# A change to a kernel

A Trainium2 kernel in raw Bass. Each change is traced through the code before it is run; then its result is given, and at the end why.

## The inputs

From the reference program:

~~~python
D_MODEL = 1024
BATCH = 1
SEQ = 256
DEPTH = 2
HEAD_DIM = 64
N_MIX_HEADS = D_MODEL // HEAD_DIM
A_Q_HEADS = N_MIX_HEADS // 2
A_KV_HEADS = 2
B_Q_HEADS = N_MIX_HEADS - A_Q_HEADS
B_KV_HEADS = 2
MIX_WIDTH = (A_Q_HEADS + B_Q_HEADS) * HEAD_DIM
QA_W = A_Q_HEADS * HEAD_DIM
KVA_W = A_KV_HEADS * HEAD_DIM
QB_W = B_Q_HEADS * HEAD_DIM
KVB_W = B_KV_HEADS * HEAD_DIM
IN_WIDTH = QA_W + 2 * KVA_W + QB_W + 2 * KVB_W
SPLITS = [QA_W, QA_W + KVA_W, QA_W + 2 * KVA_W, QA_W + 2 * KVA_W + QB_W,
          QA_W + 2 * KVA_W + QB_W + KVB_W]
BLOCK = 128
WINDOW = 128
GRID_W = 64
ROPE_THETA = 10000.0
ROPE_FREQS = HEAD_DIM // 4
PEER_HEADS = 8
PEER_NKEYS = 128
PEER_EXPERTS = PEER_NKEYS * PEER_NKEYS
PEER_DKEY = 256
PEER_TOPK = 16
PEER_CHUNK = 128
DEEPNORM_ALPHA = (2.0 * DEPTH) ** 0.25
DEEPNORM_BETA = (8.0 * DEPTH) ** -0.25
LN_EPS = 1e-5
RMS_EPS = 1e-6
NEG_INF = -1e30
DEPTH_2 = 1
CTX_LEN = 256
H_RET = 4
RET_DK = 128
RET_DV = 128
RET_W = H_RET * RET_DV
H_GDN = 4
def setup_inputs(seed=0):
    out = dict(first_inputs(seed))
    for name, value in second_inputs(seed + 1).items():
        if name != "x":
            out[name + "_2"] = value
    return out
def setup_inputs(seed=0):
    import zlib
    import numpy as np
    out = dict(_drawn_inputs(seed))
    spreads = {}
    factors = {'qn_g': 5.567,
     'kn_g': 4.302,
     'sink': 8.0,
     'gn_a_g': 3.649,
     'gn_b_g': 3.804,
     'norm_mix_post_2': 4.389,
     'norm_ffn_post_2': 6.248,
     'ret_gn_w_2': 5.081,
     'gdn_norm_w_2': 3.755}
    for name, (base, spread) in spreads.items():
        noise = np.random.default_rng([zlib.crc32(name.encode()), seed]).standard_normal(out[name].shape)
        drawn = base * np.exp(spread * noise) if base else spread * noise
        out[name] = jnp.asarray(drawn.astype(out[name].dtype))
    for name, factor in factors.items():
        out[name] = (out[name] * factor).astype(out[name].dtype)
    return out
~~~

## The kernel

This version passes the check below. Parts that the changes do not touch are left out, as marked.

~~~python
import concourse.bass as bass
from concourse import mybir
from contextlib import ExitStack
from itertools import chain
P = 128
ALU = mybir.AluOpType
ACT = mybir.ActivationFunctionType
F32 = mybir.dt.float32
U32 = mybir.dt.uint32
AX = mybir.AxisListType.X
T, D, NC_ = 256, 1024, 2
LAYERS = 2
# ... lines 13 to 34 left out
        self.e, self.sem, self.at, self.n, self.seen = e, sem, at, 0, {}
    def wait_ge(self, sem, value):
        if value and self.seen.get(sem.num, 0) < value:
            self.seen[sem.num] = value
            self.e.wait_ge(sem, value)
# ... lines 40 to 46 left out
class Vector(Engine):
    def tt(self, o, a, b, op, *names, chain=True):
        if chain:
            self.wait_ge(self.sem, self.n)
        self.done(self.e.tensor_tensor(o, a, b, op), *names)
    def ts(self, o, a, s1, s2, op0, op1, *names, chain=True):
        if chain:
            self.wait_ge(self.sem, self.n)
        if op1 is None:
            self.done(self.e.tensor_scalar(o, a, s1, None, op0), *names)
        else:
            self.done(self.e.tensor_scalar(o, a, s1, s2, op0, op1), *names)
    def stt(self, o, a, s, b, op0, op1, *names, chain=True):
        if chain:
            self.wait_ge(self.sem, self.n)
        self.done(self.e.scalar_tensor_tensor(out=o, in0=a, scalar=s, in1=b, op0=op0, op1=op1), *names)
    def red(self, o, a, *names, op=ALU.add):
        self.wait_ge(self.sem, self.n)
        self.done(self.e.tensor_reduce(o, a, AX, op), *names)
    def cp(self, o, a, *names):
        self.wait_ge(self.sem, self.n)
        self.done(self.e.tensor_copy(o, a), *names)
# ... lines 69 to 84 left out
class Scalar(Engine):
    def act(self, o, a, f, *names, chain=True, **k):
        if chain:
            self.wait_ge(self.sem, self.n)
        self.done(self.e.activation(o, a, f, **k), *names)
    def cp(self, o, a, *names):
        self.act(o, a, ACT.Copy, *names)
class Gpsimd(Engine):
    def tt(self, o, a, b, op, *names):
        self.wait_ge(self.sem, self.n)
        self.done(self.e.tensor_tensor(o, a, b, op), *names)
# ... lines 96 to 111 left out
def bc(a, axis, n):
    u = a.unsqueeze(axis)
    s = list(u.shape)
    s[axis] = n
    return u.to_broadcast(s)
def heads(a, n):
    return a.rearrange("p (h x) -> p h x", h=n)
# ... lines 119 to 126 left out
def run(*gens):
    for _ in together(*gens):
        pass
# ... lines 130 to 146 left out
    def __init__(self, x, ar, o, t, rows, convs, convs2=()):
        def v(name, n, form, **k):
            return ar(o[name], 1024 * n).rearrange(form, **k)
        self.x, self.tag, self.ar, self.t = x, "x" if x else "ctx", ar, t
# ... lines 151 to 192 left out
def build(nc, d, out):
    import numpy as np
    ctx = ExitStack()
    with ctx:
# ... lines 197 to 214 left out
        hT_sb = sb("hT", 2048)
# ... lines 216 to 218 left out
        small = sb("small", 1000)
# ... lines 220 to 224 left out
        def tile_of(*name):
            return banks[where.get(name, 0)]
        h = h_sb[:, :].rearrange("p (c n) -> p c n", c=2)
        hT = hT_sb[:, :].rearrange("p (k t) -> p k t", k=8)
        def C(name):
            o, n = CONST_AT[name]
            return cst[:, o:o + n]
        ident = C("ident")
        small_at = [0]
        def sm(n):
            o = small_at[0]
            small_at[0] += n
            assert small_at[0] <= 1000
            return small[:, o:o + n]
        def ar(o, n):
            assert o + n <= ARENA
            return arena[:, o:o + n]
        def R(i, k):
            return ring[:, i * 1024:(i + k) * 1024]
        smalls = {n: sm(d[n].shape[1]) for n in ("qn_g", "kn_g", "sink", "a_log", "dt_bias", "ret_decay",
                                                  "b_mod", "cvec", "conv", "norm_cols")}
        asm = {n: sm(k) for n, k in (("ss", 16), ("rs", 16), ("s8", 8))}
        for i in range(2):
            asm |= {f"{n}{i}": sm(k) for n, k in (("ms", 16), ("mr", 16))}
        st = {n: sm(8) for n in ("sum", "ss", "rs")}
        sc8 = {n: sm(8) for n in ("e1", "e2", "ea", "css", "crs", "css2", "crs2")}
        gsm = [[sm(4) for _ in range(3)] for _ in range(2)]
        la = sm(16).rearrange("p (c n) -> p c n", c=2)
        be = sm(16).rearrange("p (c n) -> p c n", c=2)
        dec, cd, dcol = sm(8), sm(8), sm(8)
        modT, cmT = sm(48), sm(16)
        gsx, gsc, gs2 = sm(8), sm(8), sm(8)
        t16, cs = sm(16), sm(16)
# ... lines 258 to 260 left out
        at = Counts()
# ... lines 262 to 266 left out
        ctx_tiles = [R(i, 1)[:, 512 * j:512 * j + 512] for i in (0, 1, 2, 3, 16, 17, 18, 19) for j in range(2)]
# ... lines 268 to 286 left out
        def tensor_program(pe):
# ... lines 288 to 329 left out
            def attention(l):
                proj = ar(0, 3072).rearrange("p (c n) -> p c n", c=2)
                qkT = ar(3072, 5120).rearrange("p (i t) -> p i t", i=20)
                mix = ar(16384, 2048).rearrange("p (c n) -> p c n", c=2)
                rot = ar(18432, 1280).rearrange("p (c n) -> p c n", c=2)
                for c in range(2):
                    pe.wait_ge(*at("h", 2 * l, c))
                    for k0 in (0, 4):
                        b = fresh("hT", 2 * l, c, k0)
                        turn4(b, lambda k: h[:, c, k * P:(k + 1) * P], k0, "hT", 2 * l, c, k0)
                for i in range(3):
                    pe.wait_ge(*at("loaded", "w_in", l, i))
                    for c in range(2):
                        b = fresh("proj", l, i, c)
                        for k0 in (0, 4):
                            pe.wait_ge(*at("out", "hT", 2 * l, c, k0))
                        for k in range(8):
                            t = pe.mm(b[:, :], hT[:, k, c * P:(c + 1) * P], R(4 * i, 4)[:, k * 512:(k + 1) * 512],
# ... lines 348 to 357 stand in the diff
                        else:
                            pe.wait_ge(*at("out", "proj", l, 1, c))
                            pe.wait_ge(*at("out", "proj", l, 2, c))
                        for j in range(m):
                            q = i + j
# ... lines 363 to 371 stand in the diff
                            for cc in range(2):
                                pe.wait_ge(*at("out", "qk", l, br * 10 + i, cc))
                        for hd in (2 * k, 2 * k + 1):
# ... lines 375 to 387 stand in the diff
                    for hd in range(8):
                        g = hd // 4
                        for s in range(2):
# ... lines 391 to 404 stand in the diff
                        pe.wait_ge(*at("loaded", "w_o", l, i))
                        b = fresh("wo", l, c, i)
                        for k in range(8):
                            t = pe.mm(b[:, :], hT[:, k, c * P:(c + 1) * P], R(12 + 4 * i, 4)[:, k * 512:(k + 1) * 512],
# ... lines 409 to 412 left out
            def peer(l, background):
                qT = ar(14720, 4096).rearrange("p (m t) -> p m t", m=16)
                keys = R(12, 2)
                s = 2 * l + 1
                def turned_rows(c):
                    pe.wait_ge(*at("h", s, c))
                    for k0 in (0, 4):
                        b = fresh("hT", s, c, k0)
                        turn4(b, lambda k: h[:, c, k * P:(k + 1) * P], k0, "hT", s, c, k0)
                def queries(i, c):
                    b = fresh("q", l, i, c)
                    pe.wait_ge(*at("loaded", "wq", l, i))
                    for k0 in (0, 4):
                        pe.wait_ge(*at("out", "hT", s, c, k0))
                    for m in range(4):
                        for k in range(8):
                            t = pe.mm(b[:, m * P:(m + 1) * P], R(WQ_AT[i], 4)[:, k * 512 + m * P:k * 512 + (m + 1) * P],
                                      hT[:, k, c * P:(c + 1) * P], k == 0, k == 7)
# ... lines 431 to 433 left out
                def scores(c, hf):
                    for j in (2 * hf, 2 * hf + 1):
                        b = fresh("s", l, c, j)
                        pe.wait_ge(*at("loaded", "keys", l))
                        pe.wait_ge(*at("out", "q", l, j, c))
                        for m in range(4):
                            hp = 4 * j + m
                            t = pe.mm(b[:, m * P:(m + 1) * P], qT[:, hp, c * P:(c + 1) * P], keys[:, hp * P:(hp + 1) * P])
                        pe.done(t, ("ps", "s", l, c, j))
                    pe.tell(("used", "keys", l))
                def weighted_sum(n, two):
# ... lines 445 to 447 left out
                        t = pe.mm(two[x][:, :], diagonals[n % 2], landing(n)[:, D + 512 * x:D + 512 * x + 512],
                                  k == 0, k == 127)
# ... lines 450 to 460 stand in the diff
                        two = [fresh("acc", l, n // 128, x, among=SUMS[n // 128]) for x in range(2)]
                    weighted_sum(n, two)
# ... lines 463 to 465 left out
            def modulation(i0, i1):
# ... lines 467 to 472 left out
                for i in range(i0, i1):
                    if i > i0:
# ... lines 475 to 527 left out
            def gdn_chunk(s, dr, c, TT, among):
# ... lines 529 to 575 left out
                S = S4[:, 2 + dr, :]
# ... lines 577 to 587 left out
            def ret_chunk(s, dr, c, kd, qe, among):
                S = S4[:, dr, :]
# ... lines 590 to 622 left out
            def context_states():
                s = ctx_side
                def lane(dr):
                    TT, kd = ctx_lanes[dr]
                    for c in ((0, 1) if dr == 0 else (1, 0)):
                        yield from gdn_chunk(s, dr, c, TT, LATE)
                        yield from ret_chunk(s, dr, c, kd, None, LATE)
# ... lines 630 to 684 left out
            def moe():
# ... lines 686 to 754 left out
                def experts(wave, steps, first_load, more):
# ... lines 756 to 778 left out
                    def down(s):
# ... lines 780 to 783 left out
                        pe.wait_ge(*at("out", "hT", wave, s))
# ... lines 785 to 826 left out
        def vector_program(v):
            def take(o, *name):
                v.wait_ge(*at("ps", *name))
                v.cp(o, tile_of(*name)[:, :], ("out", *name))
            def take_kt(dst, tag, c, k0):
                v.wait_ge(*at("ps", *tag, c, k0))
                v.cp(dst[:, k0:k0 + 4, c * P:(c + 1) * P],
                     tile_of(*tag, c, k0)[:, :].rearrange("p (k t) -> p k t", k=4), ("out", *tag, c, k0))
# ... lines 835 to 857 left out
            def layer_norm_parts(s, chunks, g, b, names):
                sums, q, r = st["sum"], st["ss"], st["rs"]
                for c in chunks:
                    v.red(sums[:, c:c + 1], h[:, c, :])
# ... lines 862 to 869 left out
                v.ts(r[:, part], q[:, part], 1.0 / D, 1e-5, ALU.mult, ALU.add, ("var", s, chunks[0]))
                yield
                v.wait_ge(*at("rstd", s, chunks[0]))
                for c in chunks:
                    v.wait_ge(*at("loaded", *names[0]))
                    v.stt(h[:, c, :], h[:, c, :], r[:, c:c + 1], g, ALU.mult, ALU.mult)
# ... lines 876 to 879 left out
            def attention(l):
                proj = ar(0, 3072).rearrange("p (c n) -> p c n", c=2)
# ... lines 882 to 901 stand in the diff
                         bc(smalls["qn_g"][:, l * 64:(l + 1) * 64], 1, 8), ALU.mult)
                    v.tt(heads(x[:, 512:640], 2), heads(x[:, 512:640], 2),
                         bc(smalls["kn_g"][:, l * 64:(l + 1) * 64], 1, 2), ALU.mult, ("normed", l, c))
# ... lines 905 to 907 left out
                    tv = tmp[:, 0:320].rearrange("p (h a f) -> p h a f", h=10, a=2)
                    cc = bc(cos[:, c * 32:(c + 1) * 32].rearrange("p (a f) -> p a f", a=2), 1, 10)
                    sn = bc(sin[:, c * 32:(c + 1) * 32].rearrange("p (a f) -> p a f", a=2), 1, 10)
                    x1, x2 = xv[:, :, :, 0, :], xv[:, :, :, 1, :]
                    v.tt(rv[:, :, :, 0, :], x1, cc, ALU.mult)
                    v.tt(tv, x2, sn, ALU.mult)
# ... lines 914 to 978 stand in the diff
                        v.wait_ge(*at("ps", "wo", l, c, i))
                        v.stt(x, x, ALPHA, tile_of("wo", l, c, i)[:, :], ALU.mult, ALU.add, ("out", "wo", l, c, i))
                    layer_norm(2 * l + 1, (c,), R(1, 1), R(2, 1), (("ln1", l, 0), ("ln1", l, 1)))
# ... lines 982 to 992 left out
            def peer(l, background):
                SC2, OH = ar(4096, 1024), ar(5120, 1024)
                vv, iif = ar(8224, 128), ar(8352, 128)
                tv, f1, f2, x1, x2 = (ar(8480 + 64 * i, 64) for i in range(5))
# ... lines 997 to 1003 stand in the diff
                    for j in (2 * hf, 2 * hf + 1):
                        v.wait_ge(*at("out", "s", l, c, j))
                    yield from topk(8, P, vv, ii, sc, SC2)
                    v.cp(iif, ii)
                    v4 = vv.rearrange("p (h s k) -> p h s k", h=4, s=2)
                    i4 = iif.rearrange("p (h s k) -> p h s k", h=4, s=2)
                    cand = sc.rearrange("p (h a b) -> p h a b", h=4, a=16)
                    v.tt(cand, bc(v4[:, :, 0, :], 3, 16), bc(v4[:, :, 1, :], 2, 16), ALU.add)
                    yield
                    yield from topk(4, 256, tv, pos, sc, SC2)
                    v.ts(pu, pos, 4, None, ALU.logical_shift_right, None)
                    v.cp(f1, pu)
                    v.ts(pu, pos, 15, None, ALU.bitwise_and, None)
                    v.cp(f2, pu)
                    g, t3 = gs[:, 64 * q:64 * q + 64], heads(tv, 4)
                    v.tt(heads(g, 4), t3, t3[:, :, 0:1].to_broadcast([P, 4, 16]), ALU.subtract, ("g", l, q))
# ... lines 1020 to 1022 left out
                    for side, pf, ee in ((0, f1, x1), (1, f2, x2)):
                        v.tt(o3, bc(C("iota16"), 1, 64), bc(pf, 2, 16), ALU.is_equal)
# ... lines 1025 to 1030 left out
                    v.ts(x1, x1, float(l * NEXP), None, ALU.add, None)
                    v.cp(idx_u[:, 64 * q:64 * q + 64], x1, ("idx", l, q))
                    yield
                def weights(q):
                    g = gs[:, 64 * q:64 * q + 64]
                    v.wait_ge(*at("exp g", l, q))
                    v.red(s8[:, 0:4], heads(g, 4))
                    v.recip(s8[:, 0:4], s8[:, 0:4])
                    v.tt(heads(g, 4), heads(g, 4), bc(s8[:, 0:4], 2, 16), ALU.mult, ("weights", l, q))
                def dots(n):
# ... lines 1041 to 1043 left out
                    v.done(v.e.tensor_tensor_reduce(
                        out=row, in0=row, in1=h[:, n // 128, :], scale=1.0, scalar=0.0, op0=ALU.mult, op1=ALU.add,
                        accum_out=aa[:, n:n + 1]), ("dots", l, n))
                def finish(c):
                    for i in range(2):
                        x = h[:, c, i * 512:(i + 1) * 512]
                        v.wait_ge(*at("ps", "acc", l, c, i))
                        v.stt(x, x, ALPHA, tile_of("acc", l, c, i)[:, :], ALU.mult, ALU.add, ("out", "acc", l, c, i))
                    yield from layer_norm_parts(2 * l + 2, (c,), R(14, 1), R(15, 1), (("ln2", l, 0), ("ln2", l, 1)))
# ... lines 1053 to 1063 stand in the diff
                            pieces = route(q + 1)
                        if k in range(2, 2 + 2 * ROUTE_PIECES, 2):
                            next(pieces, None)
                        if k == WEIGHTS_AT:
                            weights(q + 1)
# ... lines 1069 to 1076 left out
            def modulation(i0, i1):
                yield
                yield
                for i in range(i0, i1):
# ... lines 1081 to 1099 left out
            def rms(tag, xn, src, ss, rs, *ready):
# ... lines 1101 to 1103 left out
                v.wait_ge(*at(tag, "rstd"))
# ... lines 1105 to 1108 left out
            def row_features(s):
# ... lines 1110 to 1117 left out
                for name, X, XT in (("Rk", s.Rk, s.RkT), ("Rq", s.Rq, s.RqT)):
                    for c in range(2):
# ... lines 1120 to 1124 left out
                        v.wait_ge(*at("rope cross", name, c))
# ... lines 1126 to 1140 left out
            def conv_features(s, kinds, at_, lane):
                cw = smalls["conv"].rearrange("p (j f) -> p j f", j=3)
                raw, cv, scr2 = s.T(at_, 2), s.T(at_ + 2, 2), s.T(at_ + 4, 1)
                ss, rs = sc8["css" + lane][:, 0:4], sc8["crs" + lane][:, 0:4]
                rw = raw.rearrange("p (m t) -> p m t", m=4)
                cvv = cv.rearrange("p (m t) -> p m t", m=4)
                for a, name, area, f0 in kinds:
# ... lines 1148 to 1163 left out
                    for c in range(2):
# ... lines 1165 to 1167 left out
                        if a != 1:
# ... lines 1169 to 1171 left out
                            v.wait_ge(*at(s.tag, name, "rstd", c))
# ... lines 1173 to 1187 left out
            def gdn_chunk(s, dr, c, TT, smalls3):
# ... lines 1189 to 1218 left out
                v.wait_ge(*at(*g, "exps"))
# ... lines 1220 to 1249 left out
                S = S4[:, 2 + dr, :]
# ... lines 1251 to 1258 left out
                v.wait_ge(*at("ps", *g, "S"))
                v.tt(heads(S, 4), heads(S, 4), bc(eg, 2, P), ALU.mult)
                v.tt(S, S, tile_of(*g, "S")[:, :], ALU.add, ("out", *g, "S"))
            def ret_chunk(s, dr, c, kd, qe, Dret):
                S = S4[:, dr, :]
# ... lines 1264 to 1283 left out
                v.wait_ge(*at("ps", *g, "S"))
                v.tt(heads(S, 4), heads(S, 4), bc(cd[:, 4 * dr:4 * dr + 4], 2, P), ALU.mult)
                v.tt(S, S, tile_of(*g, "S")[:, :], ALU.add, ("out", *g, "S"))
# ... lines 1287 to 1297 left out
            def context_states():
                s = ctx_side
                def lane(dr):
                    TT, kd = ctx_lanes[dr]
                    for c in ((0, 1) if dr == 0 else (1, 0)):
                        yield from gdn_chunk(s, dr, c, TT, gsm[dr])
                        yield from ret_chunk(s, dr, c, kd, None, None)
                yield from together(lane(0), lane(1))
                v.tell(("used", "ctx lanes"))
            def second():
# ... lines 1308 to 1343 left out
                def out_norm(kind, c, y, g, o, mean, n):
# ... lines 1345 to 1357 left out
                    v.wait_ge(*at("y rstd", kind, c))
# ... lines 1359 to 1388 left out
            def add_gated(tag, y, gate, gb, scr, w):
# ... lines 1390 to 1401 left out
                v.wait_ge(*at(tag, "rstd"))
# ... lines 1403 to 1405 left out
            def moe():
# ... lines 1407 to 1513 left out
                def experts(wave, steps, at_, more):
# ... lines 1515 to 1521 left out
                    def up(s):
# ... lines 1523 to 1526 left out
                        if s >= 2:
                            v.wait_ge(*at("ps", "hT", wave, s - 2))
                        v.tt(hd, g, ps[:, 256:512], ALU.mult, ("out", "up", wave, s), ("hidden", wave, s))
                    def turn_hidden(s):
                        v.wait_ge(*at("ps", "hT", wave, s))
                        if s >= 2:
                            v.wait_ge(*at("ps", "down", wave, s - 2, 1))
                        v.cp(m.hidT[s % 2], tile_of("hT", wave, s)[:, 0:256], ("out", "hT", wave, s))
# ... lines 1535 to 1591 left out
        def scalar_program(a):
            def take(o, *name):
                a.wait_ge(*at("ps", *name))
                a.cp(o, tile_of(*name)[:, :], ("out", *name))
            def take_kt(dst, tag, c, k0):
                a.wait_ge(*at("ps", *tag, c, k0))
                a.cp(dst[:, k0:k0 + 4, c * P:(c + 1) * P],
                     tile_of(*tag, c, k0)[:, :].rearrange("p (k t) -> p k t", k=4), ("out", *tag, c, k0))
            def turned(dst, tag, nk):
                n = 0
                for c in range(2):
                    for k0 in range(0, nk, 4):
# ... lines 1604 to 1607 left out
                        if n % 2:
                            for cc, kk in todo:
                                if (kk // 4 + cc) % 2:
                                    take_kt(dst, tag, cc, kk)
                        n += 1
            def turned_affine(dst, tag, s1, s2):
                for c in range(2):
                    yield
                    a.wait_ge(*at("ps", *tag, c, 4))
                    for j in range(4):
                        a.act(dst[:, 4 + j, c * P:(c + 1) * P], tile_of(*tag, c, 4)[:, j * P:(j + 1) * P], ACT.Identity,
                              ("out", *tag, c, 4), bias=s2[:, 4 + j:5 + j], scale=s1[:, 4 + j:5 + j])
            def squares(s, c, scratch):
                a.wait_ge(*at("cent", s, c))
                a.act(scratch, h[:, c, :], ACT.Square, ("sq", s, c), accum_out=st["ss"][:, c:c + 1])
            def rms(tag, xn, src, ss, *ready):
                for c in range(2):
                    for r in ready:
                        a.wait_ge(*at(*r, c))
                    a.act(xn[:, c, :], src[:, c, :], ACT.Square, (tag, "sq", c), accum_out=ss[:, c:c + 1])
            def attention(l):
                proj = ar(0, 3072).rearrange("p (c n) -> p c n", c=2)
                qkT = ar(3072, 5120).rearrange("p (i t) -> p i t", i=20)
                for c, k0 in ((0, 4), (1, 0)):
# ... lines 1632 to 1671 stand in the diff
                         tile_of("q", l, i, c)[:, :].rearrange("p (m t) -> p m t", m=4), ("out", "q", l, i, c))
                def scores(c, hf):
                    for j in (2 * hf, 2 * hf + 1):
                        take(SC[:, (4 * c + j) * 512:(4 * c + j + 1) * 512], "s", l, c, j)
# ... lines 1676 to 1679 left out
                def weigh(n):
                    w = aa[:, n:n + 1]
                    a.wait_ge(*at("dots", l, n))
                    a.act(w, w, ACT.Gelu)
                    a.wait_ge(*at("weights", l, n // 64))
                    a.act(w, w, ACT.Copy, scale=gs[:, n:n + 1])
# ... lines 1686 to 1696 stand in the diff
                    weigh(n)
                    if n == NORM_AT[1]:
                        squares(2 * l + 2, 0, ar(0, 1024))
# ... lines 1700 to 1705 left out
            def modulation(i0, i1):
                yield
                for i in range(i0, i1):
                    a.wait_ge(*at("ps", "mod", i))
                    if i > i0:
                        a.wait_ge(*at("ps", "mod columns", i - 1))
                    a.cp(mod_rows[0:2, :], tile_of("mod", i)[0:2, :], ("out", "mod", i))
# ... lines 1713 to 1721 left out
            def row_features(s):
                for name, _, _ in s.row_blocks:
# ... lines 1724 to 1726 left out
                    for c in range(2):
                        a.wait_ge(*at("ps", s.tag, name, c))
                        a.act(X[:, c, :], tile_of(s.tag, name, c)[:, :], ACT.Copy, ("out", s.tag, name, c),
                              scale=P ** -0.5 if name == "Rk" else 1.0)
# ... lines 1731 to 1802 left out
            def ret_chunk(s, dr, c, qe, *before):
                g = (s.tag, "ret", dr, c)
                if s.x:
                    for name in before:
                        a.wait_ge(*at(*name))
                    for hd in range(4):
                        a.act(qe[:, hd * P:(hd + 1) * P], C("up1") if dr == 0 else C("down"), ACT.Exp, (*g, "exp"),
                              scale=rd[:, 4 * dr + hd:4 * dr + hd + 1])
# ... lines 1811 to 1824 left out
            def context_states():
                s = ctx_side
                def lane(dr):
                    TT, kd = ctx_lanes[dr]
                    for c in ((0, 1) if dr == 0 else (1, 0)):
                        yield from gdn_chunk(s, dr, c, TT, gsm[dr])
                        yield from ret_chunk(s, dr, c, None)
# ... lines 1832 to 1885 left out
            def moe():
                m = moe_side
                for c in range(2):
                    a.wait_ge(*at("ps", "router", c))
                    a.act(m.sg[:, c, :], tile_of("router", c)[:, 0:64], ACT.Exp, ("router exp", c), ("out", "router", c),
                          scale=-1.0)
# ... lines 1892 to 1956 left out
        def gpsimd_program(g):
            mhalf = C("mhalf")
            def rsqrt(x, after, *name):
                g.wait_ge(*at(*after))
                g.tt(x, x, mhalf[:, 0:x.shape[-1]], ALU.pow, name)
            def attention(l):
                proj = ar(0, 3072).rearrange("p (c n) -> p c n", c=2)
                rot = ar(18432, 1280).rearrange("p (c n) -> p c n", c=2)
# ... lines 1965 to 1971 stand in the diff
                    cc = bc(C("cos1")[:, c * 32:(c + 1) * 32].rearrange("p (a f) -> p a f", a=2), 1, 10)
                    sn = bc(C("sin1")[:, c * 32:(c + 1) * 32].rearrange("p (a f) -> p a f", a=2), 1, 10)
                    g.wait_ge(*at("normed", l, c))
                    g.tt(tg, xv[:, :, :, 0, :], sn, ALU.mult)
# ... lines 1976 to 1982 stand in the diff
                def gather(n):
                    i = n % GATHERS
                    g.wait_ge(*at("idx", l, n // 64))
# ... lines 1986 to 1994 left out
                for n in range(256 + 5):
                    if n < 256:
                        gather(n)
                    if n == NORM_AT[2] + 5:
                        rsqrt(st["rs"][:, 0:1], ("var", 2 * l + 2, 0), "rstd", 2 * l + 2, 0)
# ... lines 2000 to 2003 left out
                rsqrt(st["rs"][:, 1:2], ("var", 2 * l + 2, 1), "rstd", 2 * l + 2, 1)
            counts = [0] * GATHERS
            def row_features(s):
# ... lines 2007 to 2012 left out
                for name, X in (("Rk", s.Rk), ("Rq", s.Rq)):
                    for c in range(2):
# ... lines 2015 to 2019 left out
                        g.wait_ge(*at("rope", name, c))
# ... lines 2021 to 2062 left out
            def context_states():
                s = ctx_side
                def lane(dr):
                    for c in ((0, 1) if dr == 0 else (1, 0)):
                        yield from gdn_chunk(s, dr, c, ctx_lanes[dr][0])
                        yield
# ... lines 2069 to 2143 left out
        def sync_program(sp):
# ... lines 2145 to 2151 left out
            def block(i, k, src, *names, after=(), sems=ring_sems):
                load(R(i, k)[:, 0:src.shape[-1]], src, sems[i], *names, after=after)
# ... lines 2154 to 2263 left out
        at.known = True
# ... lines 2265 to 2281 left out
def constants():
# ... lines 2283 to 2292 left out
    dist = np.abs(tok[:, :, None] - np.arange(T)[None, None, :])
# ... lines 2294 to 2315 left out
    at, o = {}, 0
    for k, v in t.items():
        at[k] = (o, v.shape[1])
        o += v.shape[1]
    return at, o, np.ascontiguousarray(np.concatenate([v.astype(f) for v in t.values()], 1))
# ... lines 2321 to 2387 left out
~~~

## The check

Each version is built for the chip and then run in the instruction-level simulator with its race detector on. The run must end, and the outputs must be finite and agree with the reference within bounds. A version can fail by a data race, a semaphore race, a deadlock, NaN or inf, wrong values, a read of memory that it has not written, or a refusal by the build. The simulator fills memory that was never written with NaN and refuses most reads of bytes that still belong to an earlier tile.

## Change 1, to the kernel above

~~~diff
--- before.py
+++ after.py
@@ -348,10 +348,10 @@
                                       k == 0, k == 7)
                         pe.done(t, ("ps", "proj", l, i, c))
                     pe.tell(("used", "w_in", l, i))
-                for i in (10, 14, 18, 0, 4, 8):
+                def turned_heads(i):
+                    m = 4 if i % 10 < 8 else 2
                     for c in range(2):
                         b = fresh("qk", l, i, c)
-                        m = 4 if i % 10 < 8 else 2
                         if i < 10:
                             pe.wait_ge(*at("rot", l, c))
                             pe.wait_ge(*at("rot2", l, c))
@@ -363,9 +363,7 @@
                             src = rot[:, c, q * 64:(q + 1) * 64] if q < 10 else proj[:, c, 128 + q * 64:192 + q * 64]
                             t = pe.tr(b[0:64, j * P:(j + 1) * P], src, ident)
                         pe.done(t, ("ps", "qk", l, i, c))
-                def softmax(br, c, lane):
-                    S = ar(8192 + 2048 * lane, 2048)
-                    voff = 640 if br == 0 else 1408
+                def scores(br, c):
                     for k in range(4):
                         b = fresh("sc", l, br, c, k)
                         for i in (0, 4, 8):
@@ -375,13 +373,13 @@
                             t = pe.mm(b[:, (hd % 2) * 256:(hd % 2) * 256 + 256],
                                       qkT[0:64, br * 10 + hd, c * P:(c + 1) * P], qkT[0:64, br * 10 + 8 + hd // 4, :])
                         pe.done(t, ("ps", "sc", l, br, c, k))
-                        yield
-                    yield
+                def values(br, c):
+                    S = ar(8192 + 2048 * (2 * c + 1 - br), 2048)
+                    voff = 640 if br == 0 else 1408
                     for i0 in range(0, 16, 4):
                         b = fresh("pT", l, br, c, i0)
                         pe.wait_ge(*at("exp", l, br, c))
                         turn4(b, lambda i: S[:, i * P:(i + 1) * P], i0, "pT", l, br, c, i0)
-                        yield
                     b = fresh("pv", l, br, c)
                     for i0 in range(0, 16, 4):
                         pe.wait_ge(*at("out", "pT", l, br, c, i0))
@@ -391,14 +389,22 @@
                             t = pe.mm(b[:, hd * 64:(hd + 1) * 64], S[:, (hd * 2 + s) * P:(hd * 2 + s + 1) * P],
                                       proj[:, s, voff + g * 64:voff + (g + 1) * 64], s == 0, s == 1)
                     pe.done(t, ("ps", "pv", l, br, c))
-                    yield
-                run(softmax(1, 0, 0), softmax(0, 0, 1), softmax(1, 1, 2), softmax(0, 1, 3))
+                for i in (10, 14, 18):
+                    turned_heads(i)
+                scores(1, 0)
+                for i in (0, 4, 8):
+                    turned_heads(i)
+                scores(1, 1)
+                scores(0, 0)
+                scores(0, 1)
+                for c in range(2):
+                    values(1, c)
+                    values(0, c)
                 for c in range(2):
                     for k0 in (0, 4):
                         b = fresh("mT", l, c, k0)
-                        pe.wait_ge(*at("mix", l, c))
+                        pe.wait_ge(*at("mix", l, k0 // 4, c))
                         turn4(b, lambda k: mix[:, c, k * P:(k + 1) * P], k0, "mT", l, c, k0)
-                for c in range(2):
                     for k0 in (0, 4):
                         pe.wait_ge(*at("out", "mT", l, c, k0))
                     for i in range(2):
@@ -450,11 +456,14 @@
                     pe.done(t, ("used", "gather", l, n))
                     if k == 127:
                         pe.tell(("ps", "acc", l, c, 0), ("ps", "acc", l, c, 1))
-                for c in range(2):
-                    turned_rows(c)
-                    for hf in range(2):
+                for hf in range(2):
+                    for c in range(2):
+                        if hf == 0 and c == 0:
+                            turned_rows(0)
                         queries(2 * hf, c)
                         queries(2 * hf + 1, c)
+                        if hf == 0 and c == 0:
+                            turned_rows(1)
                         scores(c, hf)
                 for n in range(256):
                     if n % 128 == 0:
@@ -882,20 +891,29 @@
                 qkT = ar(3072, 5120).rearrange("p (i t) -> p i t", i=20)
                 mix = ar(16384, 2048).rearrange("p (c n) -> p c n", c=2)
                 rot = ar(18432, 1280).rearrange("p (c n) -> p c n", c=2)
+                def biases(c):
+                    S = ar(8192 + 4096 * c, 2048)
+                    dist, mask = C("dist")[:, c * 256:(c + 1) * 256], C("mask")[:, c * 256:(c + 1) * 256]
+                    for hd in range(8):
+                        slope = float(np.float32(2.0 ** (-(hd + 1.0))))
+                        v.stt(S[:, hd * 256:hd * 256 + 256], dist, -slope, mask, ALU.mult, ALU.add)
                 for c, k0 in ((0, 0), (1, 4)):
                     take_kt(hT, ("hT", 2 * l), c, k0)
-                for i, c in ((0, 0), (1, 1)):
-                    take(proj[:, c, i * 512:(i + 1) * 512], "proj", l, i, c)
+                biases(0)
+                take(proj[:, 0, 0:512], "proj", l, 0, 0)
+                biases(1)
+                take(proj[:, 1, 512:1024], "proj", l, 1, 1)
                 def rope(c):
                     cos, sin = C("cos1"), C("sin1")
                     ss, rs = asm["ss"][:, 0:10], asm["rs"][:, 0:10]
-                    tmp = ar(8192 + 2048 * c, 2048)
+                    tmp = ar(10240 + 4096 * c, 2048)
                     x, r = proj[:, c, 0:640], rot[:, c, :]
                     for i in range(2):
                         v.wait_ge(*at("out", "proj", l, i, c))
                     v.tt(tmp[:, 0:640], x, x, ALU.mult)
                     v.red(ss, heads(tmp[:, 0:640], 10))
                     v.ts(rs, ss, 1.0 / 64, 1e-6, ALU.mult, ALU.add, ("rope var", l, c))
+                    yield
                     v.wait_ge(*at("rope rstd", l, c))
                     v.tt(heads(x, 10), heads(x, 10), bc(rs, 2, 64), ALU.mult)
                     v.tt(heads(x[:, 0:512], 8), heads(x[:, 0:512], 8),
@@ -914,65 +932,67 @@
                     v.tt(rv[:, :, :, 0, :], rv[:, :, :, 0, :], tv, ALU.subtract, ("rot", l, c))
                 run(rope(0), rope(1))
                 take(proj[:, 0, 1024:1536], "proj", l, 2, 0)
-                for i in (10, 18, 0, 8):
-                    m = 4 if i % 10 < 8 else 2
-                    for c in range(2):
-                        v.wait_ge(*at("ps", "qk", l, i, c))
-                        v.cp(qkT[0:64, i:i + m, c * P:(c + 1) * P],
-                             tile_of("qk", l, i, c)[0:64, 0:m * P].rearrange("p (k t) -> p k t", k=m), ("out", "qk", l, i, c))
-                def softmax(br, c, lane):
-                    S = ar(8192 + 2048 * lane, 2048)
-                    mx, den, snk = (ar(19712 + 24 * lane + 8 * i, 8) for i in range(3))
-                    dist, mask = C("dist")[:, c * 256:(c + 1) * 256], C("mask")[:, c * 256:(c + 1) * 256]
-                    if br == 1:
-                        v.wait_ge(*at("rot2", l, 0))
-                        v.wait_ge(*at("rot2", l, 1))
-                        for hd in range(8):
-                            slope = float(np.float32(2.0 ** (-(hd + 1.0))))
-                            v.stt(S[:, hd * 256:hd * 256 + 256], dist, -slope, mask, ALU.mult, ALU.add)
+                def lane(br, c):
+                    n = 2 * c + 1 - br
+                    return ar(8192 + 2048 * n, 2048), *(ar(19712 + 24 * n + 8 * i, 8) for i in range(3))
+                def scores(br, c):
+                    S, mx, den, snk = lane(br, c)
+                    if br == 0:
+                        v.wait_ge(*at("rot2", l, c))
                     for k in range(4):
-                        yield
+                        v.wait_ge(*at("ps", "sc", l, br, c, k))
+                        x, ps = S[:, k * 512:(k + 1) * 512], tile_of("sc", l, br, c, k)[:, :]
                         if br == 1:
-                            v.wait_ge(*at("ps", "sc", l, br, c, k))
-                            x = S[:, k * 512:(k + 1) * 512]
-                            v.stt(x, tile_of("sc", l, br, c, k)[:, :], 0.125, x, ALU.mult, ALU.add,
-                                  ("out", "sc", l, br, c, k))
-                    if br == 0:
-                        v.wait_ge(*at("out", "sc", l, br, c, 3))
+                            v.stt(x, ps, 0.125, x, ALU.mult, ALU.add, ("out", "sc", l, br, c, k))
+                        else:
+                            v.ts(x, ps, 0.125, None, ALU.mult, None, ("out", "sc", l, br, c, k))
                     v.red(mx, heads(S, 8), op=ALU.max)
                     if br == 1:
                         v.tt(mx, mx, smalls["sink"][:, l * 8:(l + 1) * 8], ALU.max)
                         v.tt(snk, smalls["sink"][:, l * 8:(l + 1) * 8], mx, ALU.subtract)
                     v.ts(mx, mx, -1.0, None, ALU.mult, None, ("max", l, br, c))
-                    yield
+                def values(br, c):
+                    S, mx, den, snk = lane(br, c)
                     v.wait_ge(*at("exp", l, br, c))
                     if br == 1:
                         v.tt(den, den, snk, ALU.add)
                     v.recip(den, den)
                     for i0 in range(0, 16, 4):
-                        yield
-                        if (i0 // 4) % 2 == 0:
-                            take(S[:, i0 * P:(i0 + 4) * P], "pT", l, br, c, i0)
-                    yield
+                        take(S[:, i0 * P:(i0 + 4) * P], "pT", l, br, c, i0)
                     v.wait_ge(*at("ps", "pv", l, br, c))
                     v.tt(heads(mix[:, c, br * 512:(br + 1) * 512], 8), heads(tile_of("pv", l, br, c)[:, :], 8),
                          bc(den, 2, 64), ALU.mult, ("out", "pv", l, br, c))
-                run(softmax(1, 0, 0), softmax(0, 0, 1), softmax(1, 1, 2), softmax(0, 1, 3))
-                for c in range(2):
-                    m, tmp = mix[:, c, :], ar(8192 + 4096 * c, 1024)
-                    ss, rs = asm[f"ms{c}"], asm[f"mr{c}"]
+                def squared(br, c):
+                    m, tmp = mix[:, c, br * 512:(br + 1) * 512], ar(8192 + 2048 * (2 * c + 1 - br), 512)
+                    ss, rs = (asm[f"{x}{c}"][:, 8 * br:8 * br + 8] for x in ("ms", "mr"))
                     v.tt(tmp, m, m, ALU.mult)
-                    v.red(ss, heads(tmp, 16))
-                    v.ts(rs, ss, 1.0 / 64, 1e-6, ALU.mult, ALU.add, ("mix var", l, c))
-                for c in range(2):
-                    m, rs = mix[:, c, :], asm[f"mr{c}"]
-                    v.wait_ge(*at("mix rstd", l, c))
-                    v.tt(heads(m, 16), heads(m, 16), bc(rs, 2, 64), ALU.mult)
+                    v.red(ss, heads(tmp, 8))
+                    v.ts(rs, ss, 1.0 / 64, 1e-6, ALU.mult, ALU.add, ("mix var", l, br, c))
+                def normed(br, c):
+                    m, rs = mix[:, c, br * 512:(br + 1) * 512], asm[f"mr{c}"][:, 8 * br:8 * br + 8]
+                    v.wait_ge(*at("mix rstd", l, br, c))
+                    v.tt(heads(m, 8), heads(m, 8), bc(rs, 2, 64), ALU.mult)
                     v.wait_ge(*at("loaded", "gn", l))
-                    v.tt(m, m, R(0, 1), ALU.mult, ("mix", l, c))
+                    v.tt(m, m, R(0, 1)[:, br * 512:(br + 1) * 512], ALU.mult, ("mix", l, br, c))
+                scores(1, 0)
+                for i in (0, 8):
+                    m = 4 if i < 8 else 2
+                    for c in range(2):
+                        v.wait_ge(*at("ps", "qk", l, i, c))
+                        v.cp(qkT[0:64, i:i + m, c * P:(c + 1) * P],
+                             tile_of("qk", l, i, c)[0:64, 0:m * P].rearrange("p (k t) -> p k t", k=m), ("out", "qk", l, i, c))
+                scores(1, 1)
+                scores(0, 0)
+                scores(0, 1)
+                for c in range(2):
+                    values(1, c)
+                    squared(1, c)
+                    values(0, c)
+                    squared(0, c)
+                    normed(1, c)
+                    normed(0, c)
                 v.tell(("used", "gn", l))
-                for c, k0 in ((0, 0), (1, 4)):
-                    take_kt(hT, ("mT", l), c, k0)
+                take_kt(hT, ("mT", l), 0, 0)
                 for c in range(2):
                     for i in range(2):
                         x = h[:, c, i * 512:(i + 1) * 512]
@@ -997,7 +1017,6 @@
                 ii, pos, pu = iu[:, 0:128], iu[:, 128:192], iu[:, 192:256]
                 s8 = asm["s8"]
                 s = 2 * l + 1
-                take_kt(hT, ("hT", s), 0, 0)
                 def route(q):
                     c, hf = UNITS[q]
                     sc = SC[:, 1024 * q:1024 * q + 1024]
@@ -1053,11 +1072,11 @@
                     yield
                 for _ in route(0):
                     pass
-                take_kt(hT, ("hT", s), 1, 4)
-                weights(0)
                 first = finish(0)
                 for n in range(256):
                     dots(n)
+                    if n == 1:
+                        weights(0)
                     q, k = n // 64, n % 64
                     if q < 3:
                         if k == 1:
@@ -1632,40 +1651,34 @@
                     take_kt(hT, ("hT", 2 * l), c, k0)
                 for i, c in ((0, 1), (1, 0), (2, 1)):
                     take(proj[:, c, i * 512:(i + 1) * 512], "proj", l, i, c)
-                for i in (14, 4):
+                for i, m in ((10, 4), (14, 4), (18, 2), (4, 4)):
                     for c in range(2):
                         a.wait_ge(*at("ps", "qk", l, i, c))
-                        a.cp(qkT[0:64, i:i + 4, c * P:(c + 1) * P],
-                             tile_of("qk", l, i, c)[0:64, :].rearrange("p (k t) -> p k t", k=4), ("out", "qk", l, i, c))
-                def softmax(br, c, lane):
-                    S = ar(8192 + 2048 * lane, 2048)
-                    mx, den, snk = (ar(19712 + 24 * lane + 8 * i, 8) for i in range(3))
-                    for k in range(4):
-                        yield
-                        if br == 0:
-                            a.wait_ge(*at("ps", "sc", l, br, c, k))
-                            a.act(S[:, k * 512:(k + 1) * 512], tile_of("sc", l, br, c, k)[:, :], ACT.Copy,
-                                  ("out", "sc", l, br, c, k), scale=0.125)
+                        a.cp(qkT[0:64, i:i + m, c * P:(c + 1) * P],
+                             tile_of("qk", l, i, c)[0:64, 0:m * P].rearrange("p (k t) -> p k t", k=m), ("out", "qk", l, i, c))
+                def exps(br, c):
+                    n = 2 * c + 1 - br
+                    S, (mx, den, snk) = ar(8192 + 2048 * n, 2048), (ar(19712 + 24 * n + 8 * i, 8) for i in range(3))
                     a.wait_ge(*at("max", l, br, c))
                     for hd in range(8):
                         x = S[:, hd * 256:(hd + 1) * 256]
                         a.act(x, x, ACT.Exp, ("exp", l, br, c), bias=mx[:, hd:hd + 1], accum_out=den[:, hd:hd + 1])
                     if br == 1:
                         a.act(snk, snk, ACT.Exp, ("exp", l, br, c))
-                    yield
-                    for i0 in range(0, 16, 4):
-                        yield
-                        if (i0 // 4) % 2:
-                            take(S[:, i0 * P:(i0 + 4) * P], "pT", l, br, c, i0)
-                    yield
-                run(softmax(1, 0, 0), softmax(0, 0, 1), softmax(1, 1, 2), softmax(0, 1, 3))
-                for c, k0 in ((0, 4), (1, 0)):
+                exps(1, 0)
+                exps(1, 1)
+                exps(0, 0)
+                exps(0, 1)
+                for c, k0 in ((0, 4), (1, 0), (1, 4)):
                     take_kt(hT, ("mT", l), c, k0)
                 for c in range(2):
                     squares(2 * l + 1, c, ar(8192 + 1024 * c, 1024))
             def peer(l, background):
                 qT = ar(14720, 4096).rearrange("p (m t) -> p m t", m=16)
                 s = 2 * l + 1
+                def turned_rows(c):
+                    for k0 in (0, 4):
+                        take_kt(hT, ("hT", s), c, k0)
                 def queries(i, c):
                     a.wait_ge(*at("ps", "q", l, i, c))
                     a.cp(qT[:, 4 * i:4 * i + 4, c * P:(c + 1) * P],
@@ -1686,11 +1699,14 @@
                     if n > 1:
                         a.wait_ge(*at("used", "gather", l, n - 2))
                     a.act(diagonals[n % 2], ident, ACT.Copy, ("diagonal", l, n), scale=w)
-                for c in range(2):
-                    take_kt(hT, ("hT", s), c, 4 - 4 * c)
-                    for hf in range(2):
+                for hf in range(2):
+                    for c in range(2):
+                        if hf == 0 and c == 0:
+                            turned_rows(0)
                         queries(2 * hf, c)
                         queries(2 * hf + 1, c)
+                        if hf == 0 and c == 0:
+                            turned_rows(1)
                         scores(c, hf)
                 exp_of(0)
                 for n in range(256):
@@ -1965,7 +1981,7 @@
                 for c in range(2):
                     rsqrt(asm["rs"][:, 0:10], ("rope var", l, c), "rope rstd", l, c)
                 for c in range(2):
-                    tmp = ar(8192 + 2048 * c, 2048)
+                    tmp = ar(10240 + 4096 * c, 2048)
                     xv = proj[:, c, 0:640].rearrange("p (h a w f) -> p h a w f", h=10, a=2, w=2)
                     rv = rot[:, c, :].rearrange("p (h a w f) -> p h a w f", h=10, a=2, w=2)
                     tg = tmp[:, 1024:1344].rearrange("p (h a f) -> p h a f", h=10, a=2)
@@ -1976,7 +1992,8 @@
                     g.tt(rv[:, :, :, 1, :], xv[:, :, :, 1, :], cc, ALU.mult)
                     g.tt(rv[:, :, :, 1, :], rv[:, :, :, 1, :], tg, ALU.add, ("rot2", l, c))
                 for c in range(2):
-                    rsqrt(asm[f"mr{c}"], ("mix var", l, c), "mix rstd", l, c)
+                    for br in (1, 0):
+                        rsqrt(asm[f"mr{c}"][:, 8 * br:8 * br + 8], ("mix var", l, br, c), "mix rstd", l, br, c)
                 for c in range(2):
                     rsqrt(st["rs"][:, c:c + 1], ("var", 2 * l + 1, c), "rstd", 2 * l + 1, c)
             def peer(l, background):
~~~

### Trace

1. Hunks in order.
- PE attention: `turned_heads(i)` becomes a function; `softmax` splits into `scores` and `values`; the S lane is `2*c+1-br`; `mT` waits on `("mix", l, k0//4, c)`; the `mT` and `wo` loops are fused per c.
- PE peer: loop order becomes hf outer, c inner; `turned_rows(1)` moves after the first queries.
- Vector attention: new `biases(c)` into `ar(8192+4096c, 2048)`; rope `tmp` moves to `ar(10240+4096c)`; a new `yield` in `rope` after `("rope var", l, c)`; `scores`, `values`, `squared`, `normed` per branch; all `pT` takes and the br=0 score scaling come to Vector.
- Vector peer: two `take_kt` removed; `weights(0)` moves to n == 1.
- Scalar attention: qk copies 10, 14, 18, 4; `exps` order; three `mT` takes. Scalar peer: all `hT` takes, new loop order.
- GpSimd: rope `tmp` moved; `mix rstd` per branch.

2. The new `yield` in `rope`. `run(rope(0), rope(1))` drives `together(*gens)`. The body of `together` is left out; its printed uses (`together(lane(0), lane(1))`, the removed `run(softmax(...) x4)` with yields between stages) interleave generators at their yields. The parent already called `run(rope(0), rope(1))`, so `rope` held a yield in the omitted lines 905 to 907, after `("normed", l, c)`. The new one stands earlier, between the write of `rs` and its use.

3. Which buffer holds the statistics? `ss, rs = asm["ss"][:, 0:10], asm["rs"][:, 0:10]`, with `asm = {n: sm(k) for n, k in (("ss", 16), ("rs", 16), ("s8", 8))}`. No index c appears: both chunks use the same ten columns of `small`. By contrast `ms` and `mr` are allocated per i. GpSimd also names `asm["rs"][:, 0:10]` for both c.

4. Parent order on Vector: rope(0) wrote `rs`, waited on `("rope rstd", l, 0)`, read `bc(rs, 2, 64)`, and only then yielded. rope(1) overwrote `rs` after that wait, chained on Vector's own semaphore. The shared buffer had one owner at a time.

5. New order on Vector, l = 0:
- V1 `v.tt(tmp0, x0, x0)`, V2 `v.red(ss, ...)`, V3 `v.ts(rs, ss, ..., ("rope var", 0, 0))`, yield.
- V4 waits `("out", "proj", 0, i, 1)`, `v.tt(tmp1, x1, x1)`, V5 `v.red(ss, ...)`, V6 `v.ts(rs, ss, ..., ("rope var", 0, 1))`, yield.
- V7 waits `("rope rstd", 0, 0)` and multiplies x0 by `rs`.

GpSimd: G1 waits `("rope var", 0, 0)` and runs `g.tt(x, x, mhalf, ALU.pow)` in place on `rs`; G2 waits `("rope var", 0, 1)` and does the same.

6. Is V6 ordered against G1? G1 reads and writes `rs[:, 0:10]` after V3. V6 writes the same bytes. The waits ahead of V6 are Vector's own count and the two `("out", "proj", l, i, 1)` counts: i = 0 from Scalar, i = 1 from Vector's own `take`. Scalar's copy depends on PE's projection, which depends on loads and `hT` copies; no GpSimd increment after G1 lies on that path. The first wait on `rope rstd` comes at V7, after V6. The Trainium skill, "Trainium Architecture — The Big Picture", states that the engines run in parallel and are ordered only through semaphores. V6 and G1 are two unordered writes to one SBUF range, on every schedule.

7. A second pair follows. V7 reads `rs` after G1 only, while G2, released by V6, rewrites it in place. Values also break: with G1 before V6, chunk 0 is scaled by chunk 1's variance or its inverse root; with G1 after V6, the power is applied twice. These come after the pair in step 6.

8. `biases(c)`. Targets are 8192..10240 (c=0) and 12288..14336 (c=1), equal to `lane(1, c)` with n = 0 and 2. Rope scratch is 10240..12288 and 14336..16384, lanes 1 and 3, so the two are disjoint, and GpSimd uses the same new offsets. `scores(0, c)` overwrites lane 2c+1 only after `v.wait_ge(*at("rot2", l, c))`, which covers `tg` at `tmp[:, 1024:1344]`. That wait replaces the two removed `rot2` waits. Some earlier users of 8192.. from the preceding stage are in omitted lines. The biases follow `take_kt(hT, ("hT", 2*l), 1, 4)`, itself behind `("h", 2*l, 1)`.

9. Score path. PE `scores(br, c)` waits `("out", "qk", l, br*10+i, cc)` for i in 0, 4, 8. Writers: Scalar 10, 14, 18, 4; Vector 0, 8; all six groups are covered, with m = 2 for 18 and 8 matching PE's `i % 10 < 8`. Vector `scores(1, 0)` needs only Scalar's copies and precedes its qk copies, as PE's order does. Each new `v.ts(x, ps, 0.125, ...)` has one PSUM input and an fp32 SBUF output, which is legal. How `fresh` rotates banks is left out.

10. `values` and cycles. Scalar runs exps (1,0), (1,1), (0,0), (0,1), each behind a Vector `max` emitted in the same order before any `values`. PE `values` waits `exp`, transposes S, then waits the four `pT` copies, now all on Vector. The copy for i0 overwrites `S[:, i0*P:(i0+4)*P]` after `("ps", "pT", ..., i0)`; later transposes read other columns. `squared(br, c)` reuses the first 512 columns of the lane after `("ps", "pv")`, when PE has finished reading S. No cycle shows in the printed waits.

11. Mix norm. `mr{c}[:, 8*br:8*br+8]` is disjoint per branch and chunk; GpSimd order (1,c), (0,c) matches Vector's `squared` order, and `normed` waits its own `mix rstd`. PE's k0 = 0 reads mix columns 0..512 (br 0), k0 = 4 reads 512..1024 (br 1), matching `k0 // 4`. `mT` takes: Vector (0,0), Scalar (0,4), (1,0), (1,4); PE issues `wo` for c = 0 before `mT` for c = 1, and neither consumer blocks it.

12. Peer order. Scores are now emitted (c,hf) = (0,0), (1,0), (0,1), (1,1) on PE and Scalar alike. `SC` index `4c+j` is unchanged. `UNITS` is left out; `route(0)` reads `SC[:, 0:1024]`, the first pair produced. Scalar now writes all four `hT` pieces in PE's order.

13. `weights(0)` at n == 1. Scalar `weigh(0)` waits `("dots", l, 0)` and then `("weights", l, 0)`. Vector issues dots(0), dots(1), then `weights(0)`, which needs `exp g` from `exp_of(0)`, emitted before Scalar's loop. The waits inside `dots` and `gather` are partly left out; `GATHERS` is not printed. `route` shows no use of `s8` in its printed lines.

14. Weighing. The certain fault is step 6: in layer 0, Vector's second write of `asm["rs"][:, 0:10]` has no semaphore path to GpSimd's in-place `pow` on it, and the race detector should report it early in the first attention, before wrong or non-finite values reach an output. Bank rotation and the gather waits are unseen and give no printed fault; a hang there would arise later. The forecast is a data race in SBUF.

Verdict before the run: it fails with a data race (chance of passing: 4 in 100).

### Result

The version failed with a data race.

~~~text
RaceCondition: Single-core race (core 0)
WRITE(small) without proper synchronization with prior op WRITE(small) which is Pool instruction #7, but this WRITE is only synchronized with Pool instructions through #6.
Prior Instruction I-1805 :  PL TensorTensor wait:S[pool_done]>=1 out=[dt.float32@small_set+428:[[1000, 128], [1, 10]]] in=[dt.float32@small_set+428:[[1000, 128], [1, 10]], dt.float32@cst_set+3602:[[3746, 128], [1, 10]]] op=AluOpType.pow  update:S[pool_done]++1
Current Instruction I-10924 : DVE TensorScalarPtr wait:S[dve_done]>=40 out=[dt.float32@small_set+428:[[1000, 128], [1, 10]]] in=[dt.float32@small_set+412:[[1000, 128], [1, 10]], 0.015625, 0.000001] op0=AluOpType.mult reverse0=False op1=AluOpType.add reverse1=False apply_transpose=False is_tensor_scalar_addr=False is_scalar_tensor_tensor=False is_tensor_tensor_scan=False negate_second_output=False  update:S[dve_done]++1
~~~

## Trying a fix

Step 6 found it. Pool instruction #7, I-1805, is G1's `pow` at small_set+428; I-10924 is V6, reading `ss` at 412 and writing `rs` at 428, synchronized only through #6. Each chunk needs its own `rs`; chunk 1 can use `ss` in place, which takes no new columns.

~~~diff
--- before.py
+++ after.py
@@ -906,5 +906,5 @@
                 def rope(c):
                     cos, sin = C("cos1"), C("sin1")
-                    ss, rs = asm["ss"][:, 0:10], asm["rs"][:, 0:10]
+                    ss, rs = asm["ss"][:, 0:10], asm[("rs", "ss")[c]][:, 0:10]
                     tmp = ar(10240 + 4096 * c, 2048)
                     x, r = proj[:, c, 0:640], rot[:, c, :]
@@ -1980,5 +1980,5 @@
                 rot = ar(18432, 1280).rearrange("p (c n) -> p c n", c=2)
                 for c in range(2):
-                    rsqrt(asm["rs"][:, 0:10], ("rope var", l, c), "rope rstd", l, c)
+                    rsqrt(asm[("rs", "ss")[c]][:, 0:10], ("rope var", l, c), "rope rstd", l, c)
                 for c in range(2):
                     tmp = ar(10240 + 4096 * c, 2048)
~~~

Chunk 0's `rs` is now written only by V3 and G1, and chunk 1's statistics stay in `ss` after V3 has read the old sums, so both steps 6 and 7 close. The next layer's `v.red(ss, ...)` follows Vector's wait for chunk 1's root. The space total is unchanged. The remaining risk is a second fault in left-out lines: bank rotation, earlier arena users under `biases`, or the moved peer waits. Chance of passing: 66 in 100.

The patched version passed the check.

The run confirms that the reported pair is gone and that no second fault stops this input; the patched version was not run on a chip. The patch cures the fault: each chunk's statistic has its own ten columns, on Vector and GpSimd alike. It adds no wait and keeps the new `yield` and the rest of the change. It gives up only chunk 1's raw sums, overwritten in place, which no printed line reads later. Taking back the new `yield` would close the pair too, but it would undo that part of the change.

## Why change 1 failed

The deciding rule comes from the Trainium skill, "Trainium Architecture — The Big Picture": engines run in parallel and synchronize only through semaphores. Before the change, `rope(0)` passed its `rope rstd` wait and read `rs` before `rope(1)` wrote it.

A chip would be harmed either way (not run). If G1's result lands before V6's write, chunk 0's `bc(rs, 2, 64)` read finds chunk 1's statistic. If it lands after, G2 applies the power to a value already rooted, so chunk 1 is scaled by a wrong statistic.

The trace in hindsight. Step 6 decided it, and step 7 named a second pair on the same columns; both hold.

Steps 2 and 4 rested on left-out lines: the body of `together` and an inferred `yield` after `("normed", l, c)`. The message supports the interleaving. Step 8 left earlier users of 8192 unseen, and the message does not name the layer that step 14 gives.

The pair of step 7 is absent from the patched version, because G2 now writes `asm["ss"]` while V7 reads `asm["rs"]`. That version keeps the remaining changes, so `fresh` rotation, `UNITS` and the `gather` waits gave no failure in the simulator; this settles nothing about the chip.

To carry over. When a `yield` is added between a write and the cross-engine wait that follows it in interleaved generators, check that each buffer live across that point which another generator writes is separate per generator, here chosen by `c`, on both engines.
